# A change to a kernel

A Trainium2 kernel in Tile for eight cores. Each change is traced through the code before it is run; then its result is given, and at the end why.

## The inputs

From the reference program:

~~~python
D_MODEL = 1024
BATCH = 1
SEQ = 256
DEPTH = 2
D_FF = 2816
NORM_EPS = 1e-5
CONV_W = 3
HEAD_SIZE = 64
N_HEADS = D_MODEL // HEAD_SIZE
D_DECAY_LORA = 64
D_AAA_LORA = 64
D_MV_LORA = 32
D_GATE_LORA = 160
GN_EPS = 64e-5
N_MIX = 6
N_CONV = (DEPTH + 1) // 2
N_RWKV = DEPTH // 2
N_VRES = max(N_RWKV - 1, 0)
kernel_name = "hybrid_shortconv_rwkv7_macaron"
_drawn_inputs = setup_float32
def setup_float32(seed: int = 0) -> dict:
    key = jax.random.key(0)
    ks = iter(jax.random.split(key, 40))
    nrm = lambda shape, scale: jax.random.normal(next(ks), shape, jnp.float32) * scale
    uni = lambda shape, lo, hi: jax.random.uniform(next(ks), shape, jnp.float32, lo, hi)
    D, F, H, N = D_MODEL, D_FF, N_HEADS, HEAD_SIZE
    R = N_RWKV
    return {
        "x": nrm((BATCH, SEQ, D), 1.0),
        "norm_g": 1.0 + nrm((DEPTH, 3, D), 0.02),
        "final_g": 1.0 + nrm((D,), 0.02),
        "ffn_w_gu": nrm((DEPTH, 2, D, 2 * F), D ** -0.5),
        "ffn_w_d": nrm((DEPTH, 2, F, D), F ** -0.5),
        "conv_w_in": nrm((N_CONV, D, 3 * D), D ** -0.5),
        "conv_w": nrm((N_CONV, CONV_W, D), CONV_W ** -0.5),
        "conv_w_out": nrm((N_CONV, D, D), D ** -0.5),
        "rwkv_mu": uni((R, N_MIX, D), 0.0, 1.0),
        "rwkv_w_rkv": nrm((R, 3, D, D), D ** -0.5),
        "rwkv_w0": uni((R, D), -5.0, 1.0),
        "rwkv_w1": nrm((R, D, D_DECAY_LORA), D ** -0.5),
        "rwkv_w2": nrm((R, D_DECAY_LORA, D), 0.1 * D_DECAY_LORA ** -0.5),
        "rwkv_a0": nrm((R, D), 0.1),
        "rwkv_a1": nrm((R, D, D_AAA_LORA), D ** -0.5),
        "rwkv_a2": nrm((R, D_AAA_LORA, D), 0.1 * D_AAA_LORA ** -0.5),
        "rwkv_g1": nrm((R, D, D_GATE_LORA), D ** -0.5),
        "rwkv_g2": nrm((R, D_GATE_LORA, D), D_GATE_LORA ** -0.5),
        "rwkv_k_k": 0.85 + nrm((R, D), 0.02),
        "rwkv_k_a": 1.0 + nrm((R, D), 0.02),
        "rwkv_r_k": nrm((R, H, N), 0.1),
        "rwkv_ln_w": 1.0 + nrm((R, D), 0.02),
        "rwkv_ln_b": nrm((R, D), 0.02),
        "rwkv_w_o": nrm((R, D, D), D ** -0.5),
        "rwkv_v0": 1.0 + nrm((N_VRES, D), 0.1),
        "rwkv_v1": nrm((N_VRES, D, D_MV_LORA), D ** -0.5),
        "rwkv_v2": nrm((N_VRES, D_MV_LORA, D), 0.1 * D_MV_LORA ** -0.5),
    }
def setup_float32(seed=0):
    import zlib
    import numpy as np
    out = dict(_drawn_inputs(seed))
    spreads = {}
    factors = {'final_g': 21.532,
     'rwkv_w1': 8.0,
     'rwkv_w2': 8.0,
     'rwkv_a0': 2.925,
     'rwkv_a1': 4.096,
     'rwkv_a2': 3.281,
     'rwkv_k_k': 200.0,
     'rwkv_k_a': 6.442,
     'rwkv_ln_w': 58.918,
     'rwkv_ln_b': 61.254}
    for name, (base, spread) in spreads.items():
        noise = np.random.default_rng([zlib.crc32(name.encode()), seed]).standard_normal(out[name].shape)
        drawn = base * np.exp(spread * noise) if base else spread * noise
        out[name] = __import__('jax').numpy.asarray(drawn.astype(out[name].dtype))
    for name, factor in factors.items():
        out[name] = (out[name] * factor).astype(out[name].dtype)
    return out
def setup_inputs():
    return {k: jnp.asarray(v).astype(jnp.bfloat16) for k, v in setup_float32(0).items()}
~~~

## The kernel

This version passes the check below. Parts that the changes do not touch are left out, as marked.

~~~python
import math
import concourse.bass as bass
from concourse import mybir
BF = mybir.dt.bfloat16
F32 = mybir.dt.float32
ACTF = mybir.ActivationFunctionType
ALU = mybir.AluOpType
S8 = ("core_a", "core_b", "hbm")
T = 128
KT = 8
FF = 352
CH = [(0, 128), (128, 128), (256, 96)]
def input_shard_spec():
    return {
        "ffn_w_d": (None, None, S8, None),
        "conv_w": (None, None, S8),
        "conv_w_out": (None, S8, None),
        "rwkv_w_rkv": (None, None, None, S8),
        "rwkv_w0": (None, S8),
        "rwkv_w2": (None, None, S8),
        "rwkv_a0": (None, S8),
        "rwkv_a2": (None, None, S8),
        "rwkv_g2": (None, None, S8),
        "rwkv_k_k": (None, S8),
        "rwkv_k_a": (None, S8),
        "rwkv_r_k": (None, S8, None),
        "rwkv_ln_w": (None, S8),
        "rwkv_ln_b": (None, S8),
        "rwkv_w_o": (None, S8, None),
    }
class Op:
    __slots__ = ("idx", "name", "runs", "cost", "reads", "writes", "deps", "succ", "prio", "start", "end", "fin", "eng",
                 "dma", "bg", "inst", "lat", "hf", "stage", "cols", "guard", "force", "tail")
def region(ap):
    esz = {F32: 4, BF: 2}.get(ap.dtype, 4)
    dims = ap.ap
    row = dims[0][0]
    off = ap.offset
    if not isinstance(off, int):
        return (ap.tensor.name, 0, 128, 0, 1 << 30)
    p0 = ap.start_partition()
    f0 = off - p0 * row
    f1 = f0 + sum(s * (n - 1) for s, n in dims[1:]) + 1
    return (ap.tensor.name, p0, p0 + dims[0][1], f0 * esz, f1 * esz)
def is_ap(x):
    return isinstance(x, bass.AP) or type(x).__name__ == "AP"
def onchip(ap):
    return str(ap.space) in ("SB", "PSUM") or str(ap.space).endswith(".SB") or str(ap.space).endswith(".PSUM")
def fsize(ap):
    n = 1
    for _, c in ap.ap[1:]:
        n *= c
    return n
def op_cost(eng, name, out, aps, kw):
    n = fsize(out)
    psum = any(str(x.space).endswith("PSUM") for x in aps)
    wide = any(x.dtype == F32 for x in aps) or out.dtype == F32
    if eng == "PE":
        if name == "transpose":
            return 0.07
        f = 4.0 if any(x.dtype == F32 for x in aps) else 1.0
        return 0.003 + 0.000515 * n * f
    if eng == "DV":
        ptr = 0.061 if any(is_ap(kw.get(s)) for s in ("scalar", "scalar1", "scalar2")) else 0.0
        if name == "memset":
            return 0.01 + 0.001 * n
        if name == "tensor_copy" or name == "tensor_scalar":
            per = 0.00104 if psum else (0.00052 if wide else 0.00036)
        elif name == "tensor_tensor_scan":
            per = 0.0019
        else:
            per = 0.00104 if (wide or psum or name == "scalar_tensor_tensor") else 0.00052
        return 0.067 + ptr + per * n
    if eng == "AC":
        ptr = 0.093 * sum(1 for s in ("scale", "bias") if is_ap(kw.get(s)))
        return (0.051 if psum else 0.093) + ptr + 0.00083 * n + (0.093 if kw.get("accum_out") is not None else 0)
    if ALU.pow in (kw.get("op"), kw.get("op1")):
        return 0.35 + 0.16 * n
    if name == "affine_select":
        return 0.3
    return 0.04 + 0.0027 * n
PASSES, HOLD, AHEAD, URG, FIX, STALE = 100, 0.06, 1.4, 4.0, 1, 60
TAIL = [0.0, 0.0, 0.0]
LEADS = [4.11, 0, 7.68, 0.85, 0.48, 1, -2.55, -0.09]
OUTLAT = {"PE": 0.2, "DV": 0.15, "AC": 0.155, "PO": 0.12, "X": 0.35, "LD": 2.05}
TICK, PHASE = 3.41333, 2.07
class Rec:
    def __init__(self, tc):
        self.tc, self.nc = tc, tc.nc
        self.ops = []
        self.open = {}
        self.hist = {}
        self.hf = 0
        self.stage = 0
        self.tail = 0
    def add(self, runs, reads, writes, dma=0.0, bg=False, name="", ghost=False):
        op = Op()
        op.idx, op.name, op.runs = len(self.ops), name, runs
        op.dma, op.bg = dma, bg
        op.hf, op.stage, op.tail = self.hf, self.stage, self.tail
        op.deps, op.succ = {}, []
        op.inst = None
        op.cols, op.guard, op.force = 0.0, None, False
        eng0 = next(iter(runs))
        for acc, regs in ((1, writes), (0, reads)):
            for rg in regs:
                bank = rg[0].startswith("bank")
                h = self.hist.setdefault(rg[0], [])
                for (o, oacc, p0, p1, b0, b1, oeng) in h:
                    if o is op:
                        continue
                    if bank:
                        need = acc or oacc or oeng != eng0 or len(runs) > 1
                    else:
                        need = (acc or oacc) and p0 < rg[2] and rg[1] < p1 and b0 < rg[4] and rg[3] < b1
                    if need:
                        op.deps[o.idx] = o
        for acc, regs in ((1, writes), (0, reads)) if not ghost else ():
            for rg in regs:
                h = self.hist[rg[0]]
                if acc and not rg[0].startswith("bank"):
                    h[:] = [e for e in h if not (rg[1] <= e[2] and e[3] <= rg[2] and rg[3] <= e[4] and e[5] <= rg[4])]
                elif acc and len(h) > 24:
                    del h[:len(h) - 24]
                h.append((op, acc, rg[1], rg[2], rg[3], rg[4], eng0 if len(runs) == 1 else "*"))
        if not ghost:
            for rg in writes + reads:
                for f in self.open.pop(rg[0], ()):
                    f.guard = op.idx
        self.ops.append(op)
        return op
    def proxy(self, eng, obj):
        rec = self
        class P:
            def __getattr__(self, name):
                fn = getattr(obj, name)
                def call(*args, **kw):
                    rec.record(eng, name, fn, args, kw)
                return call
        return P()
    def split(self, name, args, kw):
        writes, reads = [], []
        for i, x in enumerate(args):
            if is_ap(x):
                (writes if i == 0 else reads).append(x)
        for key, x in kw.items():
            if is_ap(x):
                (writes if key in ("out", "accum_out", "out_ap") else reads).append(x)
        return writes, reads
    def record(self, eng, name, fn, args, kw, bg=False):
        writes, reads = self.split(name, args, kw)
        out = writes[0]
        c = op_cost(eng, name, out, reads, dict(zip(("_", "_1", "scalar1"), args), **kw)
                    if name in ("tensor_scalar", "scalar_tensor_tensor") else kw)
        rd = list(reads)
        if name == "matmul" and not kw.get("start", True):
            rd.append(out)
        op = self.add({eng: (c, lambda: fn(*args, **kw))}, [region(x) for x in rd if onchip(x)],
                        [region(x) for x in writes if onchip(x)], bg=bg, name=name)
        if name == "matmul":
            op.cols = fsize(out) * args[1].ap[0][1] / 128 * (4 if any(x.dtype == F32 for x in reads) else 1)
        return op
    def fill(self, bank, n):
        prev = None
        for _ in range(n):
            op = self.add({"PE": (0.069, lambda: self.nc.tensor.matmul(
                bank[:, 0:128], self.zero[:, 0:128], self.zero[:, 0:128], start=True, stop=True, skip_group_check=True))},
                [region(self.zero)], [region(bank)], name="fill", ghost=True)
            op.cols, op.guard = 128.0, region(bank)[0]
            if prev is not None:
                op.deps = {prev.idx: prev}
            prev = op
            self.open.setdefault(op.guard, []).append(op)
    def either(self, fns, out, reads, bg=False):
        runs = {}
        for eng, (name, fn, kw) in fns.items():
            runs[eng] = (op_cost(eng, name, out, reads, kw), fn)
        return self.add(runs, [region(x) for x in reads], [region(out)], bg=bg, name="either")
    def small(self, out, in_):
        nc = self.nc
        return self.add({"AC": (0.38, lambda: nc.scalar.dma_start(out=out, in_=in_))}, [], [region(out)], dma=0.05, name="load")
    def load(self, out, in_, dma):
        nc = self.nc
        return self.add({"SP": (0.38, lambda: nc.sync.dma_start(out=out, in_=in_))}, [], [region(out)], dma=dma, name="load")
    def latency(self, o):
        if o.name == "load":
            return OUTLAT["LD"]
        if o.name == "exchange":
            return OUTLAT["X"]
        return OUTLAT[next(iter(o.runs))]
    def schedule(self):
        ops = self.ops
        for o in ops:
            if o.name == "fill":
                continue
            for d in o.deps.values():
                d.succ.append(o)
        for o in reversed(ops):
            own = min(c for c, _ in o.runs.values())
            if o.name == "fill":
# ... lines 201 to 212 left out
        best = None
        after = {o.idx: set() for o in ops if o.name == "load"}
        stale = 0
        for _ in range(PASSES):
            end = self.run(after)
            if best is None or end < best[0] - 0.01:
                best = (end, [(o.eng, o.start, o.end, o.fin, o.lat) for o in ops])
                stale = 0
            stale += 1
            if not self.defer(after) or stale > STALE:
                break
        for o, (o.eng, o.start, o.end, o.fin, o.lat) in zip(ops, best[1]):
            pass
    def defer(self, after):
        loads = [o for o in self.ops if o.name == "load" and "SP" in o.runs]
        hit = 0
        for x in sorted((o for o in self.ops if o.name == "exchange"), key=lambda o: o.start):
            want, s = x.start + 0.42, x.fin - x.dma
            if s < want + 0.05:
                continue
            new = [o for o in loads if o.lat < s and o.fin > want and o.prio < x.prio + URG and x.idx not in after[o.idx]]
            if new:
                first = min(o.start for o in new)
                new = [o for o in loads if o.start >= first and o.prio < x.prio + URG]
            for o in new:
                after[o.idx].add(x.idx)
            hit += bool(new)
            if hit >= FIX:
                break
        return hit
    def run(self, after):
        ops = self.ops
        free = {"PE": 0.0, "DV": 0.0, "AC": 0.0, "PO": 0.0, "SP": 0.0}
        dmafree = 0.0
        gated, fills, kill = {}, {}, {}
        cols = {}
        for o in ops:
            if o.name == "fill":
                for d in o.deps:
                    fills.setdefault(d, []).append(o)
                if isinstance(o.guard, int):
                    kill.setdefault(o.guard, []).append(o)
        def rate(t):
            q = int((t + PHASE) / TICK)
            if cols.get(q - 1, 0) < 3060:
                return 1.62
            return 0.82 if cols.get(q - 2, 0) < 3060 else 1.0
        for l, xs in after.items():
            for x in xs:
                gated.setdefault(x, []).append(ops[l])
        ndep = {o.idx: len(o.deps) + len(after.get(o.idx, ())) for o in ops}
        est, low, dirty = {}, {}, set(free)
        ready = {e: [] for e in free}
        eff = [o.prio + TAIL[o.tail] + (LEADS[o.stage] if o.hf == 0 and o.name != "load" and not o.bg else 0.0) + (1e6 if o.force else 0.0) for o in ops]
        def release(o):
            e = {}
            for eng in o.runs:
                t = 0.0
                for d in o.deps.values():
                    if d.eng == "PE" and eng == "PE":
                        t = max(t, d.start + 0.001)
# ... lines 274 to 277 left out
                for x in after.get(o.idx, ()):
                    t = max(t, ops[x].start - 0.86)
                e[eng] = t
                ready[eng].append(o)
                dirty.add(eng)
            est[o.idx] = e
        for o in ops:
            o.lat = 0.0
            if o.name == "fill":
                o.eng, o.start, o.end, o.fin = "PE", 1e9, 1e9, 1e9
            if not ndep[o.idx]:
                release(o)
        left = sum(o.name != "fill" for o in ops)
        dead = set()
        while left:
            best = None
            for eng, lst in ready.items():
# ... lines 295 to 300 left out
                if eng == "SP":
                    t0 = max(t0, dmafree - AHEAD)
                if best is None or t0 < best[0]:
                    best = (t0, eng)
# ... lines 305 to 308 left out
            for o in cand:
# ... lines 310 to 317 left out
                if c > 0.15 and o.name not in ("load", "fill"):
                    if any(est[x.idx][eng] < t0 + c - HOLD and eff[x.idx] > eff[o.idx] + 1.0 for x in ready[eng] if x is not o):
                        continue
                pick = o
# ... lines 322 to 361 left out
            for s in o.succ + gated.get(o.idx, []) + fills.get(o.idx, []):
# ... lines 363 to 365 left out
                if ndep[s.idx] == 0:
                    release(s)
        return max(o.fin for o in ops if o.name != "fill")
    def emit(self):
        order = sorted((o for o in self.ops if o.start < 1e8), key=lambda o: (o.start, o.idx))
        pace = []
        first = min(o.start for o in self.ops if o.name == "exchange") - 4.0
        info = mybir.DependencyInfo(mybir.DependencyClass.Sync, mybir.DependencyReason.DATA)
        for o in order:
            r = o.runs[o.eng][1]()
            o.inst = r
            if o.name == "load" and o.eng == "SP":
                gate = None
                for g in reversed(pace):
                    if g.end <= o.lat - 1.45:
                        gate = g
                        break
                if gate is not None and o.start > first:
                    self.tc.add_manual_dep(r.ins, gate.inst.ins.name, info, reason="paced load")
            elif o.eng in ("DV", "AC") and r is not None and o.name != "load":
                pace.append(o)
class NC:
    pass
class K:
    def __init__(self, tc, ins, outs, sb, pp):
        self.tc, self.ins, self.out = tc, ins, outs[0]
        self.sb, self.pp = sb, pp
        rec = self.rec = Rec(tc)
        nc = self.nc = NC()
        nc.tensor, nc.vector = rec.proxy("PE", tc.nc.tensor), rec.proxy("DV", tc.nc.vector)
        nc.scalar, nc.gpsimd = rec.proxy("AC", tc.nc.scalar), rec.proxy("PO", tc.nc.gpsimd)
        self.banks = [pp.tile([128, 512], F32, name=f"bank{i}") for i in range(8)]
        self.cache = {}
        self.hf = 0
    @property
    def hf(self):
        return self.rec.hf
    @hf.setter
    def hf(self, h):
        self.rec.hf = h
    def ps(self, bank, shape, dt=F32):
        base = self.banks[bank][:]
        if dt == BF:
            base = base.bitcast(BF)
        n = 1
        for d in shape[1:]:
            n *= d
        view = base[0:shape[0], 0:n]
        if len(shape) == 3:
            view = view.rearrange("p (a b) -> p a b", a=shape[1])
        return view
    def w(self, shape, dt, tag, bufs=None):
        key = f"{tag}_{self.hf}"
        if key not in self.cache:
            self.cache[key] = self.sb.tile(shape, dt, name="w_" + key)
        return self.cache[key]
    def const(self, shape, dt, name):
        return self.sb.tile(shape, dt, name=name)
    def store(self, h, ob, c0, c1):
        self.rec.add({"SP": (0.38, lambda: self.tc.nc.sync.dma_start(
            out=self.out[0, h * 128:h * 128 + 128, c0:c1], in_=ob[:, c0:c1]))}, [region(ob[:, c0:c1])], [], dma=0.4, name="load")
    def scaled(self, out, in_, sc, bg=False):
        nc = self.tc.nc
        reads = [in_] + ([sc] if is_ap(sc) else [])
        self.rec.either({
            "DV": ("tensor_scalar", lambda: nc.vector.tensor_scalar(out, in_, sc, None, op0=ALU.mult), {"scalar1": sc}),
            "AC": ("activation", lambda: nc.scalar.activation(out, in_, ACTF.Copy, scale=sc), {"scale": sc}),
        }, out, reads, bg=bg)
    def table(self, in_, func):
        junk = self.const([128, 1], F32, f"tab{len(self.rec.ops)}")
        self.rec.add({"AC": (1.4, lambda: self.tc.nc.scalar.activation(junk[:], in_, func))}, [region(in_)],
                     [region(junk[:])], name="table").force = True
    def square_sum(self, junk, x, acc):
        nc = self.tc.nc
        self.rec.add({
            "AC": (0.61, lambda: nc.scalar.activation(junk, x, ACTF.Square, accum_out=acc)),
            "DV": (0.6, lambda: nc.vector.scalar_tensor_tensor(junk, x, 1.0, x, op0=ALU.mult, op1=ALU.mult, accum_out=acc)),
        }, [region(x)], [region(junk), region(acc)], name="either")
    def tt(self, out, in0, in1, op):
        nc = self.tc.nc
        self.rec.either({
            "DV": ("tensor_tensor", lambda: nc.vector.tensor_tensor(out, in0, in1, op=op), {}),
            "PO": ("tensor_tensor", lambda: nc.gpsimd.tensor_tensor(out, in0, in1, op=op), {}),
        }, out, [in0, in1])
    def fold(self, dst, src, j0, n, mi):
# ... lines 451 to 453 left out
        def act():
            r = None
            for j in range(j0, j0 + n):
                r = nc.scalar.activation(dst[:, j, :], src[:, j, :], ACTF.Copy, scale=self.cm[:, j, mi:mi + 1])
            return r
        self.rec.add({
            "DV": (0.067 + 0.00104 * n * w, lambda: nc.vector.tensor_tensor(
                out, in_, self.cmb[:, j0:j0 + n, mi].unsqueeze(2).to_broadcast([128, n, w]), op=ALU.mult)),
            "AC": (n * (0.186 + 0.00083 * w), act),
            "PO": (0.04 + 0.0027 * n * w, lambda: nc.gpsimd.tensor_tensor(
                out, in_, self.cmb[:, j0:j0 + n, mi].unsqueeze(2).to_broadcast([128, n, w]), op=ALU.mult)),
        }, [region(in_), region(self.cm[:]), region(self.cmb[:])], [region(out)], bg=True, name="fold")
    def copy(self, out, in_):
        nc = self.tc.nc
        self.rec.either({
            "DV": ("tensor_copy", lambda: nc.vector.tensor_copy(out, in_), {}),
            "AC": ("activation", lambda: nc.scalar.copy(out, in_), {}),
        }, out, [in_])
def build_consts(k):
# ... lines 473 to 477 left out
    def sel(dst, src, pattern, base, cm, op, fill):
        g.affine_select(out=dst, in_=src, pattern=pattern, base=base, channel_multiplier=cm,
                        compare_op=op, fill=fill)
# ... lines 481 to 495 left out
def build_masks(k):
# ... lines 497 to 499 left out
    def sel(dst, src, pattern, base, cm, op, fill):
        g.affine_select(out=dst, in_=src, pattern=pattern, base=base, channel_multiplier=cm,
                        compare_op=op, fill=fill)
    def blockdiag(name, b):
        t = k.const([128, 128], F32, name)
        n = 128 // b
        t3 = t[:].rearrange("p (n b) -> p n b", n=n)
        o3 = ones[:].rearrange("p (n b) -> p n b", n=n)
        sel(t3, o3, [[-b, n], [0, b]], 0, 1, ALU.is_ge, 0.0)
        sel(t3, t3, [[b, n], [0, b]], b - 1, -1, ALU.is_ge, 0.0)
        return t
    k.bd = {b: blockdiag(f"bd{b}", b) for b in (8, 32, 64)}
    su = k.const([128, 128], F32, "su")
    sel(su[:], ones[:], [[1, 128]], 0, -1, ALU.is_gt, 0.0)
    sl = k.const([128, 128], F32, "sl")
    sel(sl[:], ones[:], [[-1, 128]], 0, 1, ALU.is_gt, 0.0)
    iu = k.const([128, 128], F32, "iu")
    sel(iu[:], ones[:], [[1, 128]], 0, -1, ALU.is_ge, 0.0)
    m4 = k.const([128, 4, 128], F32, "mask4")
    for j, m in enumerate((su, iu, su, iu)):
        k.copy(m4[:, j, :], m[:])
    k.mask4 = m4
    k.m8l = k.const([128, 128], F32, "m8l")
    k.tt(k.m8l[:], k.bd[8][:], sl[:], ALU.mult)
    k.m8u = k.const([128, 128], F32, "m8u")
    k.tt(k.m8u[:], k.bd[8][:], su[:], ALU.mult)
    k.mu_ = []
    for lev, (b, pb) in enumerate(((32, 8), (128, 32))):
# ... lines 528 to 532 left out
        up = k.const([128, 128], BF, f"mu{lev}")
        k.tt(up[:], d[:], sl[:], ALU.mult)
        k.mu_.append(up)
    blk = k.const([128, 128], BF, "blk")
# ... lines 537 to 541 left out
def load_gains(k):
    k.gr = k.const([6, 1024], BF, "grows")
    k.rec.small(k.gr[:], k.ins["norm_g"].rearrange("l s d -> (l s) d")).force = True
def load_conv(k):
    k.vw = k.const([3, 128], BF, "wrows")
    k.rec.load(k.vw[:], k.ins["conv_w"][0], 0.2)
# ... lines 548 to 560 left out
def gain_columns(k):
    nc = k.nc
    pt = k.ps(7, [128, 8, 6], BF)
    for j in range(KT):
        nc.tensor.transpose(pt[:, j, :], k.gr[:, j::8], k.identb[0:6, 0:6])
    k.cg = k.const([128, 8, 6], F32, "cg")
    nc.vector.tensor_copy(k.cg[:], pt[:])
    k.own = k.const([128, 7], F32, "own")
    nc.gpsimd.tensor_copy(k.own[:, 0:6], k.cg[:, bass.ds(k.pidg, 1), :])
def conv_columns(k):
    nc = k.nc
    pc = k.ps(7, [128, 4], BF)
    nc.tensor.transpose(pc[:, 0:3], k.vw[:], k.identb[0:3, 0:3])
    cw = k.const([128, 3], F32, "cw")
    nc.vector.tensor_copy(cw[:], pc[:, 0:3])
    k.dcw = k.const([128, 3, 128], BF, "dcw")
    for i in range(3):
        nc.vector.tensor_scalar(k.dcw[:, i, :], k.identb[:], cw[:, i:i + 1], None, op0=ALU.mult)
# ... lines 579 to 593 left out
    def c(name, i=0):
        a = k.col[name] + i
        return cv[:, a:a + 1]
# ... lines 597 to 605 left out
def rstd_from_ss(k, ss, scale, eps, shape, tag):
    nc = k.nc
    ms = k.w(shape, F32, tag + "_ms", 2)
    nc.vector.tensor_scalar(ms[:], ss, scale, eps, op0=ALU.mult, op1=ALU.add)
    rs = k.w(shape, F32, tag + "_rs", 2)
    nc.gpsimd.tensor_tensor(rs[:], ms[:], k.mhalf[:, 0:shape[1]], op=ALU.pow)
    return rs
def rstd(k, n):
    nc = k.nc
    ms = k.w([128, 1], F32, "n_ms")
    nc.vector.tensor_reduce(ms[:], k.ssd[n - 1][k.hf][:, :, 0], mybir.AxisListType.X, ALU.add)
    rs = k.w([128, 1], F32, "n_rs")
    nc.gpsimd.tensor_tensor(rs[:], ms[:], k.mhalf[:, 0:1], op=ALU.pow)
    return rs
def rstd_bc(k, rs):
    nc = k.nc
    bp = k.ps(4 * k.hf + 3, [128, 128])
    nc.tensor.matmul(bp[:], rs[:].to_broadcast([128, 128]), k.ident[:], start=True, stop=True)
    return bp
class Out:
    def __init__(self, k, hf, lhs, nk, flip=False, bank=1):
        self.k, self.hf, self.lhs, self.nk, self.flip = k, hf, lhs, nk, flip
        self.done = 0
        self.mo = [k.ps(4 * hf + bank, [128, 4, 128]), k.ps(4 * hf + 2, [128, 4, 128])]
    def mm(self, kc, rhs):
        self.k.rec.tail = 1
        for m in range(8):
            a, b = (rhs, self.lhs(kc, m)) if self.flip else (self.lhs(kc, m), rhs)
            self.k.nc.tensor.matmul(self.mo[m // 4][:, m % 4, :], a, b, start=(self.done == 0 and m % 4 == 0),
                                    stop=(self.done == self.nk - 1), skip_group_check=True)
        self.done += 1
    def send(self, n, scale):
        k, nc = self.k, self.k.nc
        src = k.w([128, 8, 128], BF, "rssrc", 4)
        k.scaled(src[:, 0:4, :], self.mo[0][:], scale)
        k.scaled(src[:, 4:8, :], self.mo[1][:], scale)
        k.exchange(n, self.hf, 0, k.rsd[n][self.hf], src, rearrange="R p S f -> S p R f")
        if n < 5 or self.hf == 0:
            k.rec.fill(k.ps(4 * self.hf + 1, [128, 512]), 40)
def recv(k, n, hf):
    nc = k.nc
    k.rec.tail = 2
    rd = k.rsd[n][hf]
# ... lines 649 to 656 left out
    if early:
        nc.scalar.activation(sq[:], sp[:], ACTF.Square)
        nc.vector.tensor_scalar(asrc[:], sp[:], k.own[:, n + 1:n + 2], None, op0=ALU.mult)
        k.exchange(n, hf, 1, k.agd[n][hf], asrc, repeat="R p f -> S p R f")
        k.copy(k.xres[hf][:], sp[:])
    else:
        nc.vector.scalar_tensor_tensor(asrc[:], sp[:], k.own[:, n + 1:n + 2], k.xg[hf][:], op0=ALU.mult, op1=ALU.add)
        k.exchange(n, hf, 1, k.agd[n][hf], asrc, repeat="R p f -> S p R f")
        nc.vector.tensor_tensor(k.xres[hf][:], sp[:], k.xres[hf][:], op=ALU.add)
        nc.scalar.activation(sq[:], k.xres[hf][:], ACTF.Square)
    pss = k.ps(4 * hf, [128, 1])
    nc.tensor.matmul(pss[:], sq[:], k.onesb[:], start=True, stop=True)
    ssl = k.w([128, 1], F32, "ssl")
    nc.vector.tensor_scalar(ssl[:], pss[:], 1.0 / 1024, 1e-5 / 8, op0=ALU.mult, op1=ALU.add)
    k.exchange(n, hf, 2, k.ssd[n][hf], ssl, repeat="R p f -> S p R f")
# ... lines 672 to 674 left out
    k.rec.tail = 0
def recv_last(k, n, hf):
    nc = k.nc
    k.rec.tail = 2
    rd = k.rsd[n][hf]
# ... lines 680 to 685 left out
    k.exchange(n, hf, 1, k.agd[n][hf], asrc, repeat="R p f -> S p R f")
    sq = k.w([128, 128], BF, "sqx")
    ssl = k.w([128, 1], F32, "ssl")
    nc.scalar.activation(sq[:], sp[:], ACTF.Square, scale=1.0 / 32, accum_out=ssl[:])
    k.exchange(n, hf, 2, k.ssd[n][hf], ssl, repeat="R p f -> S p R f")
    k.xa[hf] = k.agd[n][hf]
    k.rec.tail = 0
def gain_row(k):
    nc = k.nc
    dg = k.const([128, 128], F32, "dgrow")
    nc.vector.tensor_scalar(dg[:], k.ident[:], k.own[:, 6:7], None, op0=ALU.mult)
    bp = k.ps(3, [128, 128])
    nc.tensor.matmul(bp[:], k.ones[:], dg[:], start=True, stop=True)
    k.grow = k.const([128, 128], F32, "grow")
    k.copy(k.grow[:], bp[:])
class St:
    pass
def ffn_gate(k, st, hf, gp):
    st.s = k.w([128, FF], BF, "silu")
    k.nc.scalar.activation(st.s[:], gp[:, 0:FF], ACTF.Silu, scale=st.rs[:])
    st.h = k.w([128, 384], BF, "h")
    st.hT = k.w([128, 3, 128], BF, "hT")
def ffn_h(k, st):
    nc = k.nc
    hp = k.ps(4 * k.hf + 3, [128, 3, 128], BF)
    stt = dict(op0=ALU.mult, op1=ALU.mult)
    nc.vector.scalar_tensor_tensor(st.h[:, 128:FF], st.up1[:, 0:FF - 128], st.rs[:], st.s[:, 128:FF], **stt)
    nc.tensor.transpose(hp[:, 1, :], st.h[:, 128:256], k.identb[:])
    nc.tensor.transpose(hp[:, 2, :], st.h[:, 256:384], k.identb[:])
    k.copy(st.hT[:, 1:3, :], hp[:, 1:3, :])
    nc.vector.scalar_tensor_tensor(st.h[:, 0:128], st.up0[:, 0:128], st.rs[:], st.s[:, 0:128], **stt)
    nc.tensor.transpose(hp[:, 0, :], st.h[:, 0:128], k.identb[:])
    k.copy(st.hT[:, 0, :], hp[:, 0, :])
def ffn_tail(k, st, n, f, hf):
    wd = k.wd[f]
    out = Out(k, hf, lambda kc, m: wd[0:CH[kc][1], kc, m::8], 3, n == 5, 0)
    out.mm(1, st.hT[:, 1, :])
    out.mm(2, st.hT[0:96, 2, :])
    out.mm(0, st.hT[:, 0, :])
    out.send(n, 0.5)
def ffn_up(k, st, hf, xa, wg):
    st.up0 = k.ps(4 * hf + 1, [128, 512])
    st.up1 = k.ps(4 * hf + 2, [128, 512])
    for j in range(KT):
        k.nc.tensor.matmul(st.up1[:, 0:FF - 128], xa[:, j, :], wg[:, 1, j, 128:FF], start=(j == 0), stop=(j == KT - 1))
    for j in range(KT):
        k.nc.tensor.matmul(st.up0[:, 0:128], xa[:, j, :], wg[:, 1, j, 0:128], start=(j == 0), stop=(j == KT - 1))
    ffn_h(k, st)
def ffn(k, n, f, hf, last=False):
    nc = k.nc
    k.rec.stage = n
    k.hf = hf
# ... lines 738 to 746 left out
    ffn_tail(k, st, n, f, hf)
    recv_last(k, n, hf) if last else recv(k, n, hf)
def conv(k, n, hf):
    nc = k.nc
    k.rec.stage = n
    k.hf = hf
# ... lines 753 to 757 left out
    for i, bank in ((1, b + 1), (2, b + 2), (0, b)):
# ... lines 759 to 763 left out
    gcs = k.w([128, 128], F32, "gcs", 2)
    k.copy(gcs[:], gc[:])
    bp = rstd_bc(k, rs)
    p = k.w([128, 128], F32, "pcv", 2)
    v.tensor_tensor(p[:], gcs[:], hh[:], op=ALU.mult)
    rsb2 = k.w([128, 128], F32, "rsb2", 2)
    a.activation(rsb2[:], bp[:], ACTF.Square)
    rsb = k.w([128, 128], F32, "rsb", 2)
    k.copy(rsb[:], bp[:])
    z = k.zt[hf]
    if hf == 0:
# ... lines 775 to 784 left out
    v.tensor_tensor(y[:], pz[:], gbs[:], op=ALU.mult)
    out = Out(k, hf, lambda kc, m: k.wco[:, m::8], 1)
    out.mm(0, y[:])
    out.send(n, 1.0)
    recv(k, n, hf)
def rwkv(k, n, hf):
    nc = k.nc
    k.rec.stage = n
    k.hf = hf
    v, a, pe = nc.vector, nc.scalar, nc.tensor
    b = 4 * hf
    xa = k.xa[hf]
    if hf == 0:
        k.table(k.cache["silu_1"][:, 0:1], ACTF.Exp)
    rs = rstd(k, n)
    bp = rstd_bc(k, rs)
    xn, xd = k.xn[hf], k.xd[hf]
    if hf == 0:
        v.memset(xn[:, :, 0:2], 0.0)
    else:
        v.tensor_copy(xn[:, :, 0:2], k.xn[0][:, :, 128:130])
    for j in range(0, KT, 2):
        v.tensor_tensor(xn[:, j:j + 2, 2:130], xa[:, j:j + 2, :], bp[:].unsqueeze(1).to_broadcast([128, 2, 128]), op=ALU.mult)
    for j in range(0, KT, 4):
        v.tensor_tensor(xd[:, j:j + 4, :], xn[:, j:j + 4, 1:129], xn[:, j:j + 4, 2:130], op=ALU.subtract)
    def proj(dst, w, x, start, stop=False):
        for j in range(KT):
            pe.matmul(dst, w(j), x(j), start=(start and j == 0), stop=(stop and j == KT - 1), skip_group_check=True)
    xf = lambda j: xn[:, j, 2:130]
    xdf = lambda j: xd[:, j, :]
    pwa, pk = k.ps(b + 2, [128, 128]), k.ps(b, [128, 128])
    prv = k.ps(b + 3, [128, 2, 128])
    pr, pv = prv[:, 0, :], prv[:, 1, :]
    p2 = k.ps(b + 1, [128, 2, 128])
    def rkv(i, dst, d, start=False):
        if d:
            proj(dst, lambda j: k.rkv2[:, i, j, :], xdf, False, True)
        else:
            proj(dst, lambda j: k.rkv1[:, i, j, :], xf, start)
    proj(pwa, lambda j: k.lo1[:, j, :], xf, True)
    rkv(1, pk, False, True)
    proj(pwa, lambda j: k.lo2[:, j, :], xdf, False, True)
    twa = k.w([128, 128], BF, "twa")
    a.activation(twa[0:64, :], pwa[0:64, :], ACTF.Tanh)
    a.activation(twa[64:128, :], pwa[64:128, :], ACTF.Copy)
    rkv(1, pk, True)
    rkv(0, pr, False, True)
    rkv(2, pv, False)
    rkv(0, pr, True)
    rkv(2, pv, True)
    pe.matmul(p2[:, 0, :], k.w2p[0:64, 0, :], twa[0:64, :], start=True, stop=True)
    pe.matmul(p2[:, 1, :], k.w2p[:, 1, :], twa[:], start=True, stop=True)
    thw = k.w([128, 128], F32, "thw", 2)
    a.activation(thw[:], p2[:, 0, :], ACTF.Tanh, bias=k.hw0, scale=0.5)
    tha = k.w([128, 128], F32, "tha", 2)
    a.activation(tha[:], p2[:, 1, :], ACTF.Tanh, bias=k.ha0, scale=0.5)
    kk2 = k.w([128, 128], BF, "kk2")
    a.activation(kk2[:], pk, ACTF.Square, scale=k.c("k_k"))
    kk = k.w([128, 128], F32, "kk")
    k.scaled(kk[:], pk, k.c("k_k"))
    pn = k.ps(b + 2, [128, 2])
    pe.matmul(pn[:], kk2[:], k.blk[:, 0::64], start=True, stop=True)
    n2 = k.w([128, 2], F32, "n2")
    v.tensor_scalar(n2[:], pn[:], 1e-24, None, op0=ALU.max)
    rnt = k.w([128, 2], F32, "rnt")
    nc.gpsimd.tensor_tensor(rnt[:], n2[:], k.mhalf[:], op=ALU.pow)
    rnb = k.w([128, 2, 64], F32, "rnb")
    v.tensor_copy(rnb[:], rnt[:].unsqueeze(2).to_broadcast([128, 2, 64]))
    rn = k.ps(b + 2, [128, 128])
    pe.matmul(rn[:], rnb[:].rearrange("p a b -> p (a b)"), k.ident[:], start=True, stop=True)
    cst = 0.5 * math.exp(-0.5)
    cum = k.w([128, 129], F32, "cum")
    v.memset(cum[:, 0:1], 0.0)
    v.tensor_tensor_scan(cum[:, 1:129], k.ones[:], thw[:], 0.0, op0=ALU.add, op1=ALU.add)
    mid = k.w([128, 2], F32, "mid")
    v.tensor_scalar(mid[:, 0:1], cum[:, 64:65], cst, None, op0=ALU.mult)
    v.tensor_scalar(mid[:, 1:2], cum[:, 64:65], -cst, None, op0=ALU.mult)
    E = k.w([128, 129], F32, "E")
    a.activation(E[:], cum[:], ACTF.Exp, bias=mid[:, 0:1], scale=-cst)
    Pm = k.w([128, 128], F32, "Pm")
    a.activation(Pm[:], cum[:, 1:129], ACTF.Exp, bias=mid[:, 1:2], scale=cst)
    em = None
    if hf == 1:
        em = k.w([128, 1], F32, "em")
        a.activation(em[:], mid[:, 1:2], ACTF.Exp)
        last = k.rec.ops[-1]
        k.table(Pm[:, 0:1], ACTF.Silu)
        k.rec.ops[-1].deps[last.idx] = last
    vs = k.w([128, 128], BF, "vs", 2)
    k.copy(vs[:], pv)
    ar = k.w([128, 2, 128], BF, "ar")
    kkE = k.w([128, 128], F32, "kkE")
    k.tt(kkE[:], kk[:], E[:, 0:128], ALU.mult)
    ap_ = k.w([128, 128], F32, "ap")
    v.scalar_tensor_tensor(ap_[:], tha[:], 1.0, Pm[:], op0=ALU.add, op1=ALU.mult)
    kkp = k.w([128, 128], F32, "kkp")
    k.tt(kkp[:], kk[:], ap_[:], ALU.mult)
    bt = k.w([128, 128], BF, "bt")
    v.scalar_tensor_tensor(bt[:], kkp[:], 0.5, rn[:], op0=ALU.mult, op1=ALU.mult)
    v.scalar_tensor_tensor(ar[:, 0, :], kkE[:], -1.0, rn[:], op0=ALU.mult, op1=ALU.mult)
    q = k.w([128, 128], F32, "q")
    a.activation(q[:], tha[:], ACTF.Identity, scale=k.ka2[:, 0:1], bias=k.ka2[:, 1:2])
    kf = k.w([128, 128], F32, "kf")
    v.scalar_tensor_tensor(kf[:], q[:], 1.0, pk, op0=ALU.add, op1=ALU.mult)
    kt = k.w([128, 128], BF, "kt", 2)
    k.tt(kt[:], kf[:], Pm[:], ALU.mult)
    v.tensor_tensor(ar[:, 1, :], pr, E[:, 1:129], op=ALU.mult)
    rk = k.w([128, 128], BF, "rk", 2)
    v.scalar_tensor_tensor(rk[:], pr, k.c("r_k"), kf[:], op0=ALU.mult, op1=ALU.mult)
    pg = k.ps(b + 1, [128, 160])
    for j in range(KT):
        pe.matmul(pg[:], xf(j), k.lg1[:, j, :], start=(j == 0), stop=False)
    for j in range(KT):
        pe.matmul(pg[:], xdf(j), k.lg2[:, j, :], start=False, stop=(j == KT - 1))
    tg = k.w([128, 160], F32, "tg")
    a.activation(tg[:], pg[:], ACTF.Tanh, scale=0.5)
    sgt = k.w([128, 160], BF, "sgt")
    v.tensor_scalar(sgt[:], tg[:], 0.5, 0.5, op0=ALU.mult, op1=ALU.add)
    s0, s1 = slice(0, 64), slice(64, 128)
    pM = [k.ps(b, [128, 128]), k.ps(b + 3, [128, 128])]
    pa = [k.ps(b + 2, [128, 4, 128]), k.ps(b + 1, [128, 4, 128])]
    AK = [k.w([128, 4, 128], BF, f"AK{h}", 2) for h in range(2)]
    for h, sl in enumerate((s0, s1)):
        pe.matmul(pa[h][:, 0:2, :], bt[sl, :], ar[sl, :, :], start=True, stop=True)
        pe.matmul(pM[h][:], ar[sl, 0, :], bt[sl, :], start=True, stop=True)
        pe.matmul(pa[h][:, 2:4, :], kt[sl, :], ar[sl, :, :], start=True, stop=True)
    D = k.w([128, 2, 128], BF, "D")
    DT = k.w([128, 2, 128], BF, "DT")
    Ms = k.w([128, 2, 128], BF, "Ms")
    for h in range(2):
        v.tensor_tensor(DT[:, h, :], pa[h][:, 0, :], k.m8u[:], op=ALU.mult)
        v.tensor_tensor(D[:, h, :], pM[h][:], k.m8l[:], op=ALU.mult)
    for h in range(2):
        k.copy(Ms[:, h, :], pM[h][:])
        v.tensor_tensor(AK[h][:, 1:4, :], pa[h][:, 1:4, :], k.mask4[:, 1:4, :], op=ALU.mult)
    El = []
    for lev in range(2):
        et = k.w([128, 2, 128], BF, f"El{lev}")
        nc.gpsimd.tensor_tensor(et[:], Ms[:], k.mu_[lev][:].unsqueeze(1).to_broadcast([128, 2, 128]), op=ALU.mult)
        El.append(et)
    pgt = k.ps(b + 3, [128, 2, 128], BF)
    pe.transpose(pgt[:, 0, :], sgt[:, 0:128], k.identb[:])
    pe.transpose(pgt[0:32, 1, :], sgt[:, 128:160], k.identb[:])
    sg = k.w([128, 2, 128], BF, "sg")
    k.copy(sg[:, 0, :], pgt[:, 0, :])
    k.copy(sg[0:32, 1, :], pgt[0:32, 1, :])
    I = k.identb_ap
    DTI = k.w([128, 2, 128], BF, "DTI")
    v.tensor_tensor(DTI[:], DT[:], k.identb[:].unsqueeze(1).to_broadcast([128, 2, 128]), op=ALU.add)
    def mm2h(terms, eng, tag, bank, plus=False):
        p = k.ps(bank, [128, 2, 128])
        nt = len(terms)
        for h in range(2):
            for i, (l, r) in enumerate(terms):
                pe.matmul(p[:, h, :], l if l is I else l[:, h, :], r if r is I else r[:, h, :],
                          start=(i == 0), stop=(i == nt - 1))
        o = k.w([128, 2, 128], BF, "iv" + tag + str(hf), 1)
        if plus:
            v.tensor_tensor(o[:], p[:], k.ident[:].unsqueeze(1).to_broadcast([128, 2, 128]), op=ALU.add)
        else:
            k.copy(o[:], p[:])
        return o
    k.rec.stage = 7
    p0, p1b = b, b + 2
    D2 = mm2h([(DT, D)], "v", "D2", p0)
    D2T = mm2h([(D, DT)], "a", "D2T", p1b)
    P1T = mm2h([(D, D2T), (I, D2T), (I, DTI)], "v", "F", p0)
    P2 = mm2h([(D2T, D2)], "a", "FT", p1b, True)
    Tm = mm2h([(P1T, P2)], "v", "T", p0)
    TT = mm2h([(P2, P1T)], "a", "TT", p1b)
    tb = k.ps(b + 1, [128, 4, 128])
    pe.matmul(tb[:, 0, :], vs[:], k.cen[:], start=True, stop=True)
    vp = k.w([128, 128], BF, f"vp{hf}", 1)
    k.copy(vp[:], tb[:, 0, :])
    F = mm2h([(TT, El[0])], "v", "D2", p0)
    FT = mm2h([(El[0], TT)], "a", "D2T", p1b)
    P2T = mm2h([(F, FT)], "v", "F", p0, True)
    G = mm2h([(FT, Tm), (I, Tm)], "a", "FT", p1b)
    pe.matmul(tb[:, 3, :], k.blk[:], rk[:], start=True, stop=True)
    pe.matmul(tb[:, 2, :], k.g2a[:], sg[:, 0, :], start=True, stop=False)
    pe.matmul(tb[:, 2, :], k.g2b[0:32, :], sg[0:32, 1, :], start=False, stop=True)
    TT = mm2h([(G, P2T)], "a", "T", p1b)
    F = mm2h([(TT, El[1])], "v", "D2", p0)
    FT = mm2h([(El[1], TT)], "a", "D2T", p1b)
    bv = k.w([128, 128], F32, "bv", 2)
    v.tensor_tensor(bv[:], tb[:, 3, :], vs[:], op=ALU.mult)
    cc_ = k.w([128, 128], F32, "cterm", 2)
    v.scalar_tensor_tensor(cc_[:], bv[:], k.c("ln_b"), tb[:, 2, :], op0=ALU.add, op1=ALU.mult)
    glw = k.w([128, 128], F32, "glw", 2)
    a.activation(glw[:], tb[:, 2, :], ACTF.Copy, scale=k.c("ln_w"))
    if hf == 0:
        ptr = k.ps(b + 3, [128, 2, 128], BF)
        pe.transpose(ptr[:, 0, :], bt[:], k.identb[:])
        pe.transpose(ptr[:, 1, :], kt[:], k.identb[:])
        bk = k.w([128, 2, 128], BF, "bk", 1)
        k.copy(bk[:], ptr[:])
    k.rec.fill(k.ps(b + 3, [128, 512]), 50)
    px = tb[:, 1, :]
    for h, sl in enumerate((s0, s1)):
        pe.matmul(px[:, sl], AK[h][:, 2, :], vp[:, sl], start=(h == 0), stop=(hf == 0 and h == 1), skip_group_check=True)
    if hf == 1:
        Ss = k.w([128, 128], BF, "Ss", 1)
        v.tensor_scalar(Ss[:], k.S[:], em[:], None, op0=ALU.mult)
        pe.matmul(px, ar[:, 0, :], Ss[:], start=False, stop=True, skip_group_check=True)
    X = k.w([128, 128], BF, "X", 2)
    k.copy(X[:], px)
    for h, sl in enumerate((s0, s1)):
        pe.matmul(tb[:, 0, sl], TT[:, h, :], X[:, sl], start=True, stop=True)
    y0 = k.w([128, 128], BF, "y0")
    k.copy(y0[:], tb[:, 0, :])
    F2T = mm2h([(F, FT)], "v", "F", p0)
    def refine(y, step, slot, tag):
        out = tb[:, slot, :]
        pe.matmul(out, k.identb[:], y[:], start=True, stop=False, skip_group_check=True)
        for h, sl in enumerate((s0, s1)):
            pe.matmul(out[:, sl], step[:, h, :], y[:, sl], start=False, stop=(h == 1), skip_group_check=True)
        o = k.w([128, 128], BF, tag)
        k.copy(o[:], out)
        return o
    y1 = refine(y0, FT, 3, "y1")
    U = refine(y1, F2T, 0, "U")
    py = k.ps(b, [128, 128])
    for h, sl in enumerate((s0, s1)):
        pe.matmul(py[:, sl], AK[h][:, 3, :], vp[:, sl], start=(h == 0), stop=False, skip_group_check=True)
    if hf == 1:
        pe.matmul(py[:], ar[:, 1, :], Ss[:], start=False, stop=False, skip_group_check=True)
    for h, sl in enumerate((s0, s1)):
        pe.matmul(py[:, sl], AK[h][:, 1, :], U[:, sl], start=False, stop=(h == 1), skip_group_check=True)
    if hf == 0:
        pS = tb[:, 1, :]
        pe.matmul(pS, bk[:, 0, :], U[:], start=True, stop=False)
        pe.matmul(pS, bk[:, 1, :], vp[:], start=False, stop=True)
        k.S = k.w([128, 128], F32, "S", 1)
        v.scalar_tensor_tensor(k.S[:], pS, E[:, 128:129], k.bd[64][:], op0=ALU.mult, op1=ALU.mult)
    ysq = k.w([128, 128], BF, "ysq", 2)
    ss2 = k.w([128, 2], F32, "ss2", 2)
    for h, sl in enumerate((s0, s1)):
        a.activation(ysq[:, sl], py[:, sl], ACTF.Square, scale=0.125, accum_out=ss2[:, h:h + 1])
    rge = k.w([128, 2], F32, "rge")
    nc.gpsimd.tensor_tensor(rge[:], ss2[:], k.eps64[:, 0:2], op=ALU.add)
    rg = k.w([128, 2], F32, "rgw")
    nc.gpsimd.tensor_tensor(rg[:], rge[:], k.mhalf[:, 0:2], op=ALU.pow)
    yn = k.w([128, 128], BF, "yn", 2)
    v.tensor_tensor(yn[:].rearrange("p (h i) -> p h i", h=2), py[:].rearrange("p (h i) -> p h i", h=2),
                    rg[:].unsqueeze(2).to_broadcast([128, 2, 64]), op=ALU.mult)
    pyt = k.ps(b + 2, [128, 128], BF)
    pe.transpose(pyt[:], yn[:], k.identb[:])
    yg = k.w([128, 128], F32, "yg", 2)
    v.tensor_tensor(yg[:], pyt[:], glw[:], op=ALU.mult)
    yo = k.w([128, 128], BF, "yo", 2)
    v.tensor_tensor(yo[:], yg[:], cc_[:], op=ALU.add)
    out = Out(k, hf, lambda kc, m: k.wo[:, m::8], 1)
    out.mm(0, yo[:])
    out.send(n, 1.0)
    recv(k, n, hf)
def final(k, h):
    nc = k.nc
    k.hf = h
    k.rec.stage = 6
    xa = k.xa[h]
    ms = k.w([128, 1], F32, "n_ms")
    nc.vector.tensor_reduce(ms[:], k.ssd[5][h][:, :, 0], mybir.AxisListType.X, ALU.add)
    rse = k.w([128, 1], F32, "rse")
    nc.gpsimd.tensor_tensor(rse[:], ms[:], k.eps1[:, 0:1], op=ALU.add)
    rs = k.w([128, 1], F32, "rsw")
    nc.gpsimd.tensor_tensor(rs[:], rse[:], k.mhalf[:, 0:1], op=ALU.pow)
    ob = k.w([128, 1024], BF, "ob", 2)
    obv = ob[:].rearrange("t (p j) -> t j p", j=8)
    for p0 in (0, 64):
        nc.vector.tensor_scalar(obv[:, 0:5, p0:p0 + 64], xa[:, 0:5, p0:p0 + 64], rs[:], None, op0=ALU.mult)
        nc.scalar.activation(obv[:, 5:8, p0:p0 + 64], xa[:, 5:8, p0:p0 + 64], ACTF.Copy, scale=rs[:])
        k.store(h, ob, p0 * 8, p0 * 8 + 512)
def kernel(tc, ins, outs):
    nc = tc.nc
    ET = mybir.EngineType
    with (
        tc.sbuf_pool(name="sb", bufs=1) as sb,
        tc.psum_pool(name="pp", bufs=1) as pp,
    ):
        k = K(tc, ins, outs, sb, pp)
        rec, kn = k.rec, k.nc
        pid = nc.sync.partition_id()
        pidt = nc.tensor.partition_id()
        k.pidg = nc.gpsimd.partition_id()
        k.rsd = [[k.const([128, 8, 128], BF, f"rsd{n}{h}") for h in range(2)] for n in range(2)] * 3
        k.agd = [[k.const([128, 8, 128], BF, f"agd{n}{h}") for h in range(2)] for n in range(2)] * 3
        k.ssd = [[k.const([128, 8, 1], F32, f"ssd{n}{h}") for h in range(2)] for n in range(6)]
        k.xres = [k.const([128, 128], F32, f"xres{h}") for h in range(2)]
        k.xg = [k.const([128, 128], F32, f"xg{h}") for h in range(2)]
        k.zt = [k.const([128, 130], BF, f"zt{h}") for h in range(2)]
        k.xn = [k.const([128, 8, 130], BF, f"xn{h}") for h in range(2)]
        k.xd = [k.const([128, 8, 128], BF, f"xd{h}") for h in range(2)]
        k.xa = [None, None]
        xs = [k.const([128, 1024], BF, f"xs{h}") for h in range(2)]
        k.wg = [k.const([128, 2, 8, FF], BF, f"wg{f}") for f in range(2)] * 2
        k.wd = [k.const([128, 3, 1024], BF, f"wd{f}") for f in range(2)] * 2
        holder = {}
        def exchange(n, hf, kind, dst, src, **pat):
            def run():
                cc = holder["cc"]
                sem = cc.sems[n * 6 + hf * 3 + kind]
                inc = cc.remote_dma_broadcast_einops(dst[:], src[:], remote_sem=sem, **pat)
                cc.wait_inc(sem, inc, acquire=[dst[:]])
                return cc.last_trigger
            rec.add({"PO": (0.06, run)}, [region(src[:])], [region(dst[:])], dma=0.73 if kind < 2 else 0.1, name="exchange")
        k.exchange = exchange
        def load_wg(f, j0, j1):
            src = ins["ffn_w_gu"][f // 2, f % 2].rearrange("(p k) (g f) -> p k g f", k=8, g=2)
            for gi in range(2):
                rec.load(k.wg[f][:, gi, j0:j1, :], src[:, j0:j1, gi, bass.ds(pid * FF, FF)], 0.273 * (j1 - j0))
        def load_wd(f):
            src = ins["ffn_w_d"][f // 2, f % 2]
            rec.load(k.wd[f][:, 0, :], src[0:128], 0.76)
            rec.load(k.wd[f][:, 1, :], src[128:256], 0.76)
            rec.load(k.wd[f][0:96, 2, :], src[256:352], 0.58)
        warm = k.const([128, 1], F32, "warm")
        kn.vector.memset(warm[:], 0.0)
        kn.scalar.activation(warm[:], warm[:], ACTF.Silu)
        rec.ops[-1].runs["AC"] = (1.4, rec.ops[-1].runs["AC"][1])
        rec.ops[-1].force = True
        rec.load(xs[0][:], ins["x"][0, 0:128], 0.77)
        load_gains(k)
        load_wg(0, 0, 2)
        k.hf = 1
        rec.load(xs[1][:], ins["x"][0, 128:256], 0.77)
        k.hf = 0
        for j0 in (2, 4, 6):
            load_wg(0, j0, j0 + 2)
# ... lines 1113 to 1117 left out
        rec.zero = scr[:]
# ... lines 1119 to 1128 left out
        k.hf = 1
        for j in range(KT):
            kn.tensor.transpose(pts[1][j // 4][:, j % 4, :], xs[1][:, j::8], k.identb[:])
        k.hf = 0
        kn.vector.tensor_tensor(xT[0][:, 0:4, :], pts[0][0][:], k.cg[:, 0:4, 0].unsqueeze(2).to_broadcast([128, 4, 128]), op=ALU.mult)
        for j in range(4, KT):
            k.scaled(xT[0][:, j, :], pts[0][1][:, j - 4, :], k.cg[:, j, 0:1])
        k.hf = 1
# ... lines 1137 to 1176 left out
        k.hf = 0
        rec.stage = 1
# ... lines 1179 to 1189 left out
        def load_ffn(f):
            k.hf = 0
            rec.stage = {1: 2, 2: 3, 3: 5}[f]
            for j0 in range(0, 8, 2):
                load_wg(f, j0, j0 + 2)
            load_wd(f)
        k.hf = 1
        rec.stage = 2
# ... lines 1198 to 1205 left out
        k.hf = 0
        rec.stage = 4
# ... lines 1208 to 1219 left out
        def mixed(dst, src, mi, step):
            for j in range(0, KT, step):
                k.fold(dst, src, j, step, mi)
# ... lines 1223 to 1256 left out
~~~

## The check

Each version is built for the chip and then run in the instruction-level simulator with its race detector on. The run must end, and the outputs must be finite and agree with the reference within bounds. A version can fail by a data race, a semaphore race, a deadlock, NaN or inf, wrong values, a read of memory that it has not written, or a refusal by the build. The simulator fills memory that was never written with NaN and refuses most reads of bytes that still belong to an earlier tile. Tile gives a tile its slot at its first write; tiles of one tag take their slots in the order in which the code first writes them, while other ready work may be reordered; a deadlock over slots is found when the kernel is built.

## Change 1, to the kernel above

~~~diff
--- before.py
+++ after.py
@@ -79,9 +79,9 @@
     if name == "affine_select":
         return 0.3
     return 0.04 + 0.0027 * n
-PASSES, HOLD, AHEAD, URG, FIX, STALE = 100, 0.06, 1.4, 4.0, 1, 60
-TAIL = [0.0, 0.0, 0.0]
-LEADS = [4.11, 0, 7.68, 0.85, 0.48, 1, -2.55, -0.09]
+PASSES, HOLD, AHEAD, URG, FIX, STALE = 100, 0.1, 1.4, 6.0, 1, 60
+TAIL = [0.0, 0.0, 0.82]
+LEADS = [0.51, 1.85, 0.43, 2.03, 0.8, 1.16, -0.15, 2.82]
 OUTLAT = {"PE": 0.2, "DV": 0.15, "AC": 0.155, "PO": 0.12, "X": 0.35, "LD": 2.05}
 TICK, PHASE = 3.41333, 2.07
 class Rec:
@@ -867,9 +867,6 @@
     if hf == 1:
         em = k.w([128, 1], F32, "em")
         a.activation(em[:], mid[:, 1:2], ACTF.Exp)
-        last = k.rec.ops[-1]
-        k.table(Pm[:, 0:1], ACTF.Silu)
-        k.rec.ops[-1].deps[last.idx] = last
     vs = k.w([128, 128], BF, "vs", 2)
     k.copy(vs[:], pv)
     ar = k.w([128, 2, 128], BF, "ar")
@@ -901,22 +898,22 @@
     sgt = k.w([128, 160], BF, "sgt")
     v.tensor_scalar(sgt[:], tg[:], 0.5, 0.5, op0=ALU.mult, op1=ALU.add)
     s0, s1 = slice(0, 64), slice(64, 128)
-    pM = [k.ps(b, [128, 128]), k.ps(b + 3, [128, 128])]
+    pM = k.ps(b, [128, 2, 128])
     pa = [k.ps(b + 2, [128, 4, 128]), k.ps(b + 1, [128, 4, 128])]
     AK = [k.w([128, 4, 128], BF, f"AK{h}", 2) for h in range(2)]
     for h, sl in enumerate((s0, s1)):
         pe.matmul(pa[h][:, 0:2, :], bt[sl, :], ar[sl, :, :], start=True, stop=True)
-        pe.matmul(pM[h][:], ar[sl, 0, :], bt[sl, :], start=True, stop=True)
+        pe.matmul(pM[:, h, :], ar[sl, 0, :], bt[sl, :], start=True, stop=True)
         pe.matmul(pa[h][:, 2:4, :], kt[sl, :], ar[sl, :, :], start=True, stop=True)
     D = k.w([128, 2, 128], BF, "D")
     DT = k.w([128, 2, 128], BF, "DT")
     Ms = k.w([128, 2, 128], BF, "Ms")
+    v.tensor_tensor(D[:], pM[:], k.m8l[:].unsqueeze(1).to_broadcast([128, 2, 128]), op=ALU.mult)
     for h in range(2):
         v.tensor_tensor(DT[:, h, :], pa[h][:, 0, :], k.m8u[:], op=ALU.mult)
-        v.tensor_tensor(D[:, h, :], pM[h][:], k.m8l[:], op=ALU.mult)
     for h in range(2):
-        k.copy(Ms[:, h, :], pM[h][:])
         v.tensor_tensor(AK[h][:, 1:4, :], pa[h][:, 1:4, :], k.mask4[:, 1:4, :], op=ALU.mult)
+    k.copy(Ms[:], pM[:])
     El = []
     for lev in range(2):
         et = k.w([128, 2, 128], BF, f"El{lev}")
@@ -1024,6 +1021,8 @@
     nc.gpsimd.tensor_tensor(rge[:], ss2[:], k.eps64[:, 0:2], op=ALU.add)
     rg = k.w([128, 2], F32, "rgw")
     nc.gpsimd.tensor_tensor(rg[:], rge[:], k.mhalf[:, 0:2], op=ALU.pow)
+    if hf == 1:
+        k.table(ss2[:, 0:1], ACTF.Silu)
     yn = k.w([128, 128], BF, "yn", 2)
     v.tensor_tensor(yn[:].rearrange("p (h i) -> p h i", h=2), py[:].rearrange("p (h i) -> p h i", h=2),
                     rg[:].unsqueeze(2).to_broadcast([128, 2, 64]), op=ALU.mult)
~~~

### Trace

**Step 1. Inventory, in the diff's order.**
- Constants: `HOLD`, `URG`, `TAIL` and `LEADS` change. These are inputs to the scheduler's cost model, so they alter priorities and emission order. They touch no buffer.
- In `rwkv`, hf 1: the Silu `k.table(Pm[:, 0:1], ...)` and its manual edge to the `em` op are removed.
- `pM` changes from two tiles, in banks b and b+3, to one [128, 2, 128] view of bank b.
- The two pM matmuls now write `pM[:, h, :]`.
- D becomes one vector op over both heads. Ms becomes one copy, placed after the AK products.
- A new `k.table(ss2[:, 0:1], ACTF.Silu)` for hf 1 is placed after `rg`.

**Step 2. Constants: can a new order break a dependency?**
Emission sorts by start time, and `release` is reached only when `ndep` is zero. An op with recorded deps is therefore emitted after them. Part of `release` and most of `run` are left out, so no exact order is claimed. For the ring buffers `rsd` and `agd`, reused at n+2, the data chain matters: round n+2 is computed from round n+1, which needs every core's contribution derived from round n. That chain comes from data and does not rest on the priorities. Nothing printed fails here.

**Step 3. The removed table op.**
It read `Pm[:, 0:1]` and wrote a junk tile that nothing reads. The manual edge `k.rec.ops[-1].deps[last.idx] = last` only kept the table switch after the `em` activation. No other line uses `last`, and no wait is left without its producer. `em` still feeds `Ss`, which reads `em[:]`. Closed.

**Step 4. The new table op.**
ss2 is [128, 2], and both columns are written by the two Square activations with `accum_out=ss2[:, h:h + 1]`. The table op reads column 0, and the history in `add` records that dependency. The junk tile is [128, 1] fp32 under a name made from the op count, so it is a few bytes and new. An activation from SBUF to SBUF is legal. Its neighbours on ScalarE are the Squares before it and later copies; ScalarE is strict FIFO. If a different table set is needed, the back end's own loads handle it, as the Trainium skill's page "ScalarE: Activation LUTs" says. The value is finite and unused.

**Step 5. Shapes and space of the merged pM.**
[128, 2, 128] fp32 is 256 × 4 = 1024 bytes per partition, inside the 2048-byte bank. With hf 0, b = 0: pM is bank 0, pa[0] is bank 2, pa[1] is bank 1, and bank 3 is free for `pgt`. With hf 1, b = 4: banks 4, 6, 5 and 7.

Is bank b still needed by an earlier value? `pk` lives there and is read by `kk2`, `kk` and `kf`. Those readers are recorded earlier, and the bank rule in `add` (`need = acc or oacc or ...`) makes a pM write depend on them. Closed by that line.

**Step 6. Accumulation bits in the shared bank.**
Both matmuls use `start=True, stop=True`. The second clears the bits of the bank, not its data, and nothing accumulates onto the first. Columns 0 to 127 keep head 0's product. The values would be right if the two writes are separate in time.

**Step 7. Are the two writes separate in time?**
The operands are `ar[sl, 0, :]` and `bt[sl, :]`.
- h = 0: `sl` is `slice(0, 64)`, so the operands start at partition 0. This is a K=64 matmul on row tile 0. Output: bank b, columns 0 to 127, all four quadrants.
- h = 1: `sl` is `slice(64, 128)`, so the operands start at partition 64. This is a K=64 matmul on row tile 64. Output: the same bank b, columns 128 to 255, the same four quadrants.

The array rows are disjoint, so the two can run together. The Trainium skill's page "PSUM — Partial Sum Buffer" states that different row tiles may not access one bank at the same time, that software must synchronize them, and that such writes, from different row tiles of one tiling mode into one bank × quadrant, raise the collision error at four or more fp32 columns per matmul.

**Step 8. Does any line order them?**
Rec gives an edge from the first write to the second because they share the bank. For a PE-to-PE edge, however, `release` uses `t = max(t, d.start + 0.001)`, which orders issue only. At emission, manual deps are added only for loads. Tile serializes two different engines on a bank; two TensorE instructions get queue order only, which does not cover different row tiles. No reader lies between the writes: D and Ms read only after both. So there is no semaphore between the two.

**Step 9. Could the intervening matmuls separate them?**
In the code's order, pM[0] is followed by pa[0][2:4] (row tile 0, 256 columns), pa[1][0:2] (row tile 64, 256 columns), then pM[1]. If that order held, pM[1] would queue behind pa[1][0:2] on its own rows, and a real overlap would be unlikely.

But pM[1] and pa[1][0:2] are in different banks and have no edge between them. The pa[0][2:4] matmul also needs `kt`, which may come later than bt. The scheduler may place pM[1] next to pM[0]. The skill's TensorE page says matmuls complete in program order, but also that those on different row groups start about 4 ns apart, so the 128-column streams of neighbours overlap almost wholly. Spacing is not an ordering in any case.

**Step 10. Did the old text have the same exposure?**
Before, head 0's row tile wrote banks b and b+2, and head 1's wrote b+3 and b+1; among these `pa` and `pM` matmuls no bank was shared by disjoint row tiles. The partial-K pairs `w2p[0:64]` then full `w2p`, and `g2a` then `g2b[0:32]`, share a bank but overlap in array rows, so they are not two independent row tiles. The diff is what creates the disjoint pair.

**Step 11. The vector ops.**
D reads one PSUM input, pM, and one SBUF mask broadcast over 2 heads; this is legal, with shape [128, 2, 128] on both sides. Ms copies PSUM to bf16 SBUF, and El on GpSimd reads Ms, which is in SBUF. Both whole-tile writes precede their readers. Nothing fails.

**Step 12. Weighing.**
One fault is left: two TensorE writes from row tiles 0 and 64 into bank b (0 and 4) with no synchronization, present in both halves. It needs either a detector that judges ordering or a schedule that lets the streams overlap. The remaining doubt is whether intervening matmuls hide it. The forecast is a PSUM bank conflict, reported as a race.

Verdict before the run: it fails with a data race (chance of passing: 32 in 100).

### Result

The version failed with a data race.

~~~text
concourse.bass_interp.WorkerRaceCondition: Worker process crashed during simulation: 1 (exit code 1), 2 (exit code 1), 3 (exit code 1), 4 (exit code 1)
Worker 1 raised bass_rust.PsumBankConflict: PSUM bank conflict (core 0): PE WRITE(bank0_100) and the earlier PE WRITE(bank0_100) both use PSUM bank 0, partitions 0-31, and nothing orders them: the earlier instruction is PE instruction #1435 and engine PE is only synchronized with PE instructions through #1399. PSUM collision: two Tensor Engine matmuls from different row tiles (stationary operands at SBUF partitions 0 and 64, tiling mode 64x128) write the same PSUM bank quadrant (partitions 0-127 and 0-127) without ordering. The PE array runs different row tiles of one tiling mode concurrently; [cut]
Prior Instruction I-1482 :  PE Matmult out=[dt.float32@bank0_100_set:[[512, 128], [1, 128]]] in=[dt.bfloat16@w_bt_0_259_set:[[128, 64], [1, 128]], dt.bfloat16@w_ar_0_255_set:[[256, 64], [1, 128]]] start_tensor_calc=True stop_tensor_calc=True tile_size=(64, 128) tile_position=(0, 0) ldweights=False  layer=timed_kernel
Current Instruction I-1483 :  PE Matmult out=[dt.float32@bank0_100_set+128:[[512, 128], [1, 128]]] in=[dt.bfloat16@w_bt_0_259_set+8192:[[128, 64], [1, 128]], dt.bfloat16@w_ar_0_255_set+16384:[[256, 64], [1, 128]]] start_tensor_calc=True stop_tensor_calc=True tile_size=(64, 128) tile_position=(64, 0) ldweights=False  update:S[PE_88]+=9 layer=timed_kernel
Prior Instruction Traceback:
File "kernel.py", line 1254, in kernel
rec.emit()
File "kernel.py", line 375, in emit
r = o.runs[o.eng][1]()
File "kernel.py", line 158, in <lambda>
op = self.add({eng: (c, lambda: fn(*args, **kw))}, [region(x) for x in rd if onchip(x)],
~~~

## Trying a fix

Steps 7 and 8 found this: I-1482 (row tile 0) and I-1483 (row tile 64) write `pM` in bank0, and PE is synchronized only through #1399. An awaited link is one repair; a per-head D read between the writes supplies it and keeps one bank.

~~~diff
--- before.py
+++ after.py
@@ -902,12 +902,12 @@
     pa = [k.ps(b + 2, [128, 4, 128]), k.ps(b + 1, [128, 4, 128])]
     AK = [k.w([128, 4, 128], BF, f"AK{h}", 2) for h in range(2)]
+    D = k.w([128, 2, 128], BF, "D")
     for h, sl in enumerate((s0, s1)):
         pe.matmul(pa[h][:, 0:2, :], bt[sl, :], ar[sl, :, :], start=True, stop=True)
         pe.matmul(pM[:, h, :], ar[sl, 0, :], bt[sl, :], start=True, stop=True)
+        v.tensor_tensor(D[:, h, :], pM[:, h, :], k.m8l[:], op=ALU.mult)
         pe.matmul(pa[h][:, 2:4, :], kt[sl, :], ar[sl, :, :], start=True, stop=True)
-    D = k.w([128, 2, 128], BF, "D")
     DT = k.w([128, 2, 128], BF, "DT")
     Ms = k.w([128, 2, 128], BF, "Ms")
-    v.tensor_tensor(D[:], pM[:], k.m8l[:].unsqueeze(1).to_broadcast([128, 2, 128]), op=ALU.mult)
     for h in range(2):
         v.tensor_tensor(DT[:, h, :], pa[h][:, 0, :], k.m8u[:], op=ALU.mult)
~~~

`add` records head 0's D product after the first write and makes head 1's write depend on it. Tile serializes VectorE and TensorE on one bank, so the second matmul waits for the read, which waits for the first matmul. Both halves run this code. Space is unchanged, and the edges form no cycle. The remaining risk is a fault in the new emission order that this early stop hid; the printed dependencies show none. Chance of passing: 84 in 100.

The patched version passed the check.

The pass confirms that a wait between the two writes is enough, and that no second fault was hidden. Head 1's write now waits for head 0's D product, and that product waits for head 0's write, so the patch cures the fault, though it was not run on a chip. It gives up the merged D operation and the overlap of the two matmuls; the shared bank and the single Ms copy stay. Banks b and b+3, as before the change, would also serve.

## Why change 1 failed

The rule that decides the case is on the Trainium skill's page "PSUM — Partial Sum Buffer": different row tiles may not write one bank and quadrant unsynchronized. Before the change, `k.ps(b + 3, [128, 128])` gave head 1 its own bank, which protected these lines. A chip can be harmed where the two streams overlap: the page measured error 1004 for such a pair at four or more fp32 columns, and here there are 128.

The trace in hindsight. The forecast was right, and by the real cause. Steps 7 and 8 decided it and hold: row tiles 0 and 64 share bank b, and nothing but issue order lies between their writes.

Step 9's doubt, that intervening matmuls might hide the pair, is settled: the two instructions were emitted with consecutive ids, and the detector judges ordering. Step 12's claim for the other half is not shown by a run, since the message names bank 0 only; the patched version orders both halves. Step 2, and the exact order in step 9, rest on the partly omitted `run` and `release`. The trace named no second fault, and the passing run showed none.

To carry over. When a change merges the PSUM outputs of partial-contraction matmuls into the same quadrants of one bank, check the start partitions of their operands: different row tiles of one tiling mode need separate banks, or a real wait or an explicit drain, since disjoint columns and TensorE queue order do not separate them.
